# A change to a kernel

A Trainium2 kernel in raw Bass. Each change is traced through the code before it is run; then its result is given, and at the end why.

## The inputs

From the reference program:

~~~python
D_MODEL = 1024
BATCH = 1
SEQ = 256
DEPTH = 2
EPS = 1e-6
ROPE_THETA = 10000.0
D_FF = 2816
GDN_HEADS = 4
GDN_DK = 128
GDN_DV = 128
GDN_CONV = 4
GDN_CHUNK = 64
RET_HEADS = 4
RET_DK = 64
RET_DV = 128
RET_CHUNK = 64
DIL_HEADS = 4
DIL_DH = 128
DIL_PATTERNS = ((128, 1), (512, 4), (2048, 16))
DIFF_HEADS = 4
DIFF_DK = 64
DIFF_DV = 128
Q_BLOCK = 128
GDN_QK_W = GDN_HEADS * GDN_DK
GDN_V_W = GDN_HEADS * GDN_DV
GDN_CONV_W = 2 * GDN_QK_W + GDN_V_W
RET_QK_W = RET_HEADS * RET_DK
RET_V_W = RET_HEADS * RET_DV
IN0_SPLITS = (GDN_CONV_W, GDN_V_W, GDN_HEADS, GDN_HEADS, RET_QK_W, RET_QK_W, RET_V_W, RET_V_W)
IN0_W = sum(IN0_SPLITS)
MIX0_W = GDN_V_W + RET_V_W
DIL_W = DIL_HEADS * DIL_DH
DIFF_QK_W = DIFF_HEADS * 2 * DIFF_DK
DIFF_V_W = DIFF_HEADS * DIFF_DV
IN1_SPLITS = (DIL_W, DIL_W, DIL_W, DIFF_QK_W, DIFF_QK_W, DIFF_V_W)
IN1_W = sum(IN1_SPLITS)
MIX1_W = DIL_W + DIFF_V_W
MEM_LEN = 256
GROUP_WIDTH = D_MODEL // 2
D_MIX = 3 * GROUP_WIDTH
MOBA_HEAD_DIM = 64
def setup_inputs(seed=0):
    out = dict(first_inputs(seed))
    for name, value in second_inputs(seed + 1).items():
        if name != "x":
            out[name + "_2"] = value
    return out
def setup_inputs(seed=0):
    import zlib
    import numpy as np
    out = dict(_drawn_inputs(seed))
    spreads = {}
    factors = {'l0_ffn1_norm': 3.757,
     'l0_gdn_norm': 5.034,
     'l0_ffn2_norm': 6.21,
     'l1_ffn1_norm': 6.699,
     'l1_mix_norm': 3.939,
     'l1_lambda_q1': 5.287,
     'l1_lambda_k1': 7.792,
     'l1_lambda_q2': 4.146,
     'l1_lambda_k2': 7.163,
     'l1_diff_norm': 6.354,
     'l1_ffn2_norm': 8.0,
     'norm_g_2': 4.076,
     'moba_q_norm_2': 8.0,
     'moba_k_norm_2': 8.0,
     'hgrn_lb_logits_2': 3.26,
     'hgrn_o_norm_2': 6.318,
     'mem_norm_g_2': 8.0,
     'mem_q_norm_2': 8.0,
     'mem_k_norm_2': 8.0}
    for name, (base, spread) in spreads.items():
        noise = np.random.default_rng([zlib.crc32(name.encode()), seed]).standard_normal(out[name].shape)
        drawn = base * np.exp(spread * noise) if base else spread * noise
        out[name] = jnp.asarray(drawn.astype(out[name].dtype))
    for name, factor in factors.items():
        out[name] = (out[name] * factor).astype(out[name].dtype)
    return out
~~~

## The kernel

This version passes the check below. Parts that the changes do not touch are left out, as marked.

~~~python
import math
from contextlib import ExitStack
import numpy as np
import concourse.bass as bass
from concourse import mybir
F32 = mybir.dt.float32
F32R = mybir.dt.float32r
I32 = mybir.dt.int32
U32 = mybir.dt.uint32
ALU = mybir.AluOpType
ACT = mybir.ActivationFunctionType
AX = mybir.AxisListType.X
# ... lines 13 to 53 left out
def tables():
# ... lines 55 to 66 left out
    def rope(dim):
# ... lines 68 to 82 left out
    cos64, sin64 = rope(64)
    cos128, sin128 = rope(128)
# ... lines 85 to 125 left out
PAIRS = DC // 2
# ... lines 127 to 163 left out
ATTEND = [("pe", "turn_p", 2), ("pe", "scores", 0), ("pe", "attend", 3), ("act", "p_cols", 2), ("dve", "divide", 1),
          ("dve", "mask_max", 0), ("act", "exp", 0)]
ATTEND_TWO = ATTEND[:4] + [ATTEND[5], ATTEND[4], ATTEND[6]]
SCORES_FIRST = [ATTEND[1], ATTEND[0]] + ATTEND_TWO[2:]
ROPE = [("pe", "swap", 0), ("dve", "rope", 0)]
NORM_ROPE = NORM_COLS + [("pe", "swap", 2), ("dve", "rope", 2)]
# ... lines 170 to 185 left out
    before = RESIDUALS.get(tag)
# ... lines 187 to 196 left out
def norm_steps(tag):
    before = RESIDUALS.get(tag, "")
# ... lines 199 to 201 left out
    if tag in ("ffn1", "ffn3"):
        sums = [("dve", "residual", (before, b)) for b in range(PAIRS)]
        steps = [x for x in steps if x not in sums]
        for b in range(1, PAIRS):
            at_ = steps.index(("dve", "x_lo", (tag, 2 * b - 2)))
            steps.insert(at_, sums[b])
        steps.insert(0, sums[0])
# ... lines 209 to 249 left out
def delta_rounds():
    both = lambda *steps: [(e, k, (*a, t)) for t in range(TILES) for e, k, *a in steps]
# ... lines 252 to 263 left out
    beside = [[("pe", "turn_v", (0,)), ("pe", "turn_v", (1,)), ("dve", "v_beta", (0,)), ("dve", "v_beta", (1,))],
              [("pe", "turn_k", ()), ("dve", "k_decayed", ()), ("pe", "swap", (("r64", 0),)), ("dve", "rope", (("r64", 0),))],
              [("pe", "swap", (("r64", 1),)), ("dve", "q_decayed", ()), ("dve", "rope", (("r64", 1),))],
# ... lines 267 to 300 left out
def paired_heads(l):
# ... lines 302 to 305 left out
    for p in range(4):
# ... lines 307 to 313 left out
        out[b] += pair(p, ("pe", "turn_p"), ("dve", "divide"), ("act", "p_cols"))
# ... lines 315 to 318 left out
    for r in range(4 + 1):
        out[8 + r] += single(r + 2, ("pe", "scores")) + single(r, ("dve", "divide"), ("pe", "turn_p"), ("act", "p_cols"))
# ... lines 321 to 334 left out
    chains[1] = [[x for x in r if x[1] != "cn_lo" or x[2][0] in qk] for r in chains[1]]
    if l == 0:
        load, *stats = mem_norm(1)
        chains += [[[]] * (h + 1) + [[load]]]
    if l:
        chains += [[[]] * (h + 7) + sum(([[("pe", "turn_back", (b,)), ("act", "rows_back", (b,))], []] for b in range(PAIRS)), [])]
    places = [n + r for r in BESIDE_2]
    if l:
        places[:4] = [0, 1, 2, 2]
    panels = panel_list(f"in2_{l}", None, 4)
    panels[-1] = [x for x in panels[-1] if x[1] != "evacuate"]
    out = weave(merge(*chains), halves(panels), places)
    return (out + late_splits(f"in2_{l}") + [("dve", "gate_out", ((f"matt{l}", g),)) for g in (0, 1)]
            + y_splits(l, 8) + y_splits(l, 10))
def late_splits(name):
    n = BASE[name] + N_OF[name]
    return splits(n + 1, n + 2)
def y_splits(l, b):
    return [("act", "y_hi", (l, b)), ("dve", "y_lo", (l, b))]
def splits(*ns):
    return [(e, k, (n,)) for n in ns for e, k in (("act", "split_hi"), ("dve", "split_lo"))]
def row_stats(tag, t):
    return [("act", "sumsq", (tag, t, 0)), ("act", "sumsq", (tag, t, 1)), ("act", "row_rstd", (tag, t))]
def mem_norm(l):
    tag = f"mem{l}"
    return [("pool", "load", (tag,))] + row_stats(tag, 0) + row_stats(tag, 1) + \
        [("dve", "scale", (tag, t)) for t in (0, 1)] + [("pe", "turn_x", (tag, b)) for b in range(PAIRS)]
def all_columns(tag):
    return sum((columns(tag, b) for b in range(PAIRS)), [])
NORM_X = {("pre0", 0): "pool", ("pre0", 1): "dve", ("pre0", 2): "dve", ("pre0", 3): "pool",
          ("pre1", 0): "dve", ("pre1", 1): "dve", ("pre1", 2): "pool", ("pre1", 3): "pool"}
def scaled(tag):
    return [(NORM_X[tag, b], "norm_x", (tag, b)) for b in range(PAIRS)]
def order():
    out = [("pool", "load", ("small",)), ("pool", "zero", ()), ("act", "logs", ())]
    out += [("pe", "turn_gains", ()), ("dve", "gain_cols", ())] + [("pe", "turn_x", ("ffn0", b)) for b in range(3)]
    out += [("pe", "gate_first", (0, 0)), ("pe", "turn_x", ("ffn0", 3))] + [("pe", "gate_first", (0, b)) for b in range(1, PAIRS)]
    for b in range(PAIRS):
        out += columns("ffn0", b) + [("act", "first_hi", (0, b)), ("dve", "first_lo", (0, b))]
    for b in range(PAIRS):
        out += [("act", "first_hi", (1, b)), ("dve", "first_lo", (1, b))] + ([("act", "sq", ("ffn0", b - 1))] if b else [])
    out += [("dve", "keep_x", (0,))] + splits(2) + [("act", "sq", ("ffn0", PAIRS - 1)), ("dve", "first_gate", ())]
    out += [("dve", "keep_x", (b,)) for b in range(1, PAIRS)]
    out += square_sums("ffn0") + [("pool", "load", ("tab1",)), ("act", "wab_hi", ()), ("dve", "wab_lo", ())]
    out += [s for s in ffn_steps(0) if s[1] in UNCOUNTED or s[1] in ("norm_sum", "rstd")] + ffn_tail(0, "mix0")
    out += norm_steps("mix0")
    for p, (product, evacuate, *late) in enumerate(panel_list("in0", None, 0, 6)):
        out.append(("pe", "ab_mm", ()) if p == 1 else product)
        if p == 0:
            out += [("pe", "norm_sum", ("mix0",)), ("act", "rstd", ("mix0",))]
        his, los = [[x for x in late if x[0] == e] for e in ("act", "dve")]
        out += [evacuate] + his + [("act", "tap", (p,))]
        if p == 1:
            out += [("pe", "rstd_rows", ("mix0",)), ("dve", "rstd_cols", ("mix0",)), ("dve", "ab_scale", ()), ("act", "ab_exp", ()),
                    ("dve", "ab", ()), ("act", "softplus", ()), ("dve", "g", ())]
        out += [("dve", "conv", (p - 1,))][:p] + ([("act", "conv_silu", (p - 2,))] if p > 1 else []) + los
    conv_end = [[], [], [("dve", "conv", (5,)), ("act", "cn_sq", (("dq", 0),)), ("act", "conv_silu", (4,)), ("act", "conv_silu", (5,)), ("act", "logs", ())]]
    rest = [[x for x in r if x != ("act", "cn_sq", (("dq", 0),))] for r in delta_rounds()[1:]]
    out += weave(conv_end + rest, halves(panel_list("in0", None, 6)), BESIDE_0)
    out.remove(("act", "evacuate", ("in0", 13)))
    behind = [("dve", "evacuate", ("in0", 10)), ("dve", "half_lo", (BASE["in0"] + 13, 0))]
    out = [x for x in out if x not in behind]
    at_ = out.index(("dve", "base16", (1,))) + 1
    out[at_:at_] = behind
    out += delta_tail() + [("pool", "load", ("tab2",)), ("pool", "load", ("mem0",))]
    out += ffn_steps(1) + ffn_tail(1, "ffn2") + ffn_steps(2) + ffn_tail(2, "mix1") + norm_steps("mix1") + [("dve", "lam_mul", ())]
    first, second, *others = panel_list("in1", None, 0, 4)
    out += first[:1] + [("pe", "norm_sum", ("mix1",)), ("act", "rstd", ("mix1",)), ("pe", "half", ("in1", 1, 0)), ("pe", "half", ("in1", 1, 1))]
    out += first[1:] + second[1:] + [("pe", "lam_sum", ()), ("pe", "rstd_rows", ("mix1",)), ("dve", "rstd_cols", ("mix1",))]
    out += others[0] + [("dve", "ropes_scaled", ()), ("act", "lam_exp", ()), ("dve", "lam", ())] + others[1]
    load, *stats = mem_norm(0)
    out += [s for s in stats if s[1] != "turn_x"]
    turn = lambda name, *gs: [(e, k, ((name, g),)) for g in gs for e, k, _ in ROPE]
    out += weave([[], turn("r64b", 0, 2)], panel_list("in1", None, 4, 6), [0, 1])
    turns = [turn("r64b", 1), turn("r64b", 3) + turn("r128", 0), turn("r128", 1), turn("r128", 2, 3)]
    heads = rounds(SCORES_FIRST, [("dif", h) for h in range(4)])
    pair = lambda *steps: [(e, k, (("fo", g),)) for e, k in steps for g in (0, 1)]
    two = lambda p, *steps: [(e, k, (("dil", h),)) for e, k in steps for h in (2 * p, 2 * p + 1)]
    dilated = [[]] * 5 + [two(0, ("pe", "scores")) + two(0, ("dve", "mask_max"), ("act", "exp")),
                          two(1, ("pe", "scores")) + two(0, ("dve", "divide"), ("pe", "turn_p"), ("act", "p_cols")),
# ... lines 415 to 420 stand in the diff
    out += ffn_steps(3) + ffn_tail(3, "final")
    first, *others = panel_list("mem0")
    out += norm_steps("final") + first
    out += [("pe", "norm_sum", ("final",)), ("act", "rstd", ("final",)), others[0][0]]
    out += [(e, k, a) for b in range(PAIRS) for e, k, a in
            (("dve", "final_x", (2 * b,)), ("dve", "final_x", (2 * b + 1,)), ("act", "sq", ("pre0", b)))] + square_sums("pre0")
    out += others[0][1:]
    for l in range(2):
        if l:
            out += [("pe", "norm_sum", ("pre1",)), ("act", "rstd", ("pre1",))] + others[0] + scaled("pre1") + columns("pre1", 0) + columns("pre1", 1)
        out += others[1]
        if not l:
            out += [("pe", "norm_sum", ("pre0",)), ("act", "rstd", ("pre0",))]
        product, evacuate, *late = others[2]
        out += [product] + ([] if l else scaled("pre0") + columns("pre0", 0) + columns("pre0", 1))
        out += columns(f"pre{l}", 2) + columns(f"pre{l}", 3) + [evacuate] + late
        square, total = [[(e, k, ((f"sk{l}", g),)) for g in (0, 1)] for e, k in (("act", "cn_sq"), ("pe", "cn_sum"))]
        beside = {0: square[:1], 1: total[:1] + square[1:], 2: total[1:] + [("dve", "f_abs", (l,))], 3: []}
        if l == 0:
            beside[1] = beside[1] + [("dve", "angle", ())]
            beside[3] = [("act", "sines", ())]
        out += panel_steps(f"in2_{l}", beside, 0, 4) + [("act", "logs", ())] + last_mixer(l)
        if l == 0:
            turns = [("pe", "turn_x", ("mem1", b)) for b in range(PAIRS)]
            out += panel_steps("out2_0", {1: [("dve", "scale", ("mem1", t)) for t in (0, 1)]}, 0, 4) + turns + all_columns("mem1") + panel_steps("out2_0", None, 4)
            first, *others = panel_list("mem1")
            out += [(e, k, a) for b in range(PAIRS) for e, k, a in (("dve", "residual", ("out2_0", b)), ("act", "sq", ("pre1", b)))]
            out += square_sums("pre1") + late_splits_of("out2_0") + first
        else:
            out += panel_steps("out2_1")
    for t in range(TILES):
        for half in range(2):
            out += [("dve", "last_rows", (t, half)), ("pool", "store", (t, half))]
    return out
ORDER = order()
COUNT_AT = {}
_counts = {}
for _e, _k, _a in ORDER:
    if _k not in UNCOUNTED:
        _counts[_e] = _counts.get(_e, 0) + 1
        assert (_e, _k, _a) not in COUNT_AT, (_e, _k, _a)
        COUNT_AT[_e, _k, _a] = _counts[_e]
def at(engine, kind, *args):
    return COUNT_AT[engine, kind, args]
def build(nc, x_in, mem_in, pos_in, panels, gains, small_in, tab0, tab1, tab2, tab3, out):
    with ExitStack() as ctx:
        def sb(name, shape, dt=F32):
            return ctx.enter_context(nc.sbuf_tensor(name, shape, dt))
        def sem(name):
            return ctx.enter_context(nc.semaphore(name))
        raw = sb("raw", [P, SLOTS, PANEL])
        w_hi = sb("w_hi", [P, SLOTS, PANEL], F32R)
        w_lo = sb("w_lo", [P, SLOTS, PANEL], F32R)
        x = sb("x", [P, DC, SEQ])
        act_two = sb("act_two", [P, 12, 2, SEQ], F32R)
        act_hi, act_lo = act_two[:, :, 0], act_two[:, :, 1]
        g_two = sb("g_two", [P, 4, 2, SEQ], F32R)
        pair = sb("pair", [P, 2048])
        xn = sb("xn", [P, TILES * D])
        q_dec = sb("q_dec", [P, 4, P])[:]
        gain_c = sb("gain_c", [P, DC, len(GAINS)])
        r_b = sb("r_b", [P, SEQ])
        const = sb("const", [P, tab0.shape[1]])
        table = sb("table", [P, TABLE_W])
        small = sb("small", [P, SMALL_W])
        wab_h = sb("wab_h", [P, 64], F32R)
        wab_l = sb("wab_l", [P, 64], F32R)
        ones_r = sb("ones_r", [P, 2, P], F32R)
        stat = sb("stat", [P, 120])
        work = sb("work", [P, WORK])
        ps = ctx.enter_context(nc.psum_tensor("ps", [P, 8, 512], F32))
        gate_x, silu_buf, up_x = xn[:, 1536:2048], pair[:, 512:1024], pair[:, 1536:2048]
        sq = [pair[:, 0:512], pair[:, 512:1024]]
        sq_parts = [[g_two[:, 2 * i + j].rearrange("p a b -> p (a b)") for j in range(2)] for i in range(2)]
        rs = [pair[:, 1024:1536], pair[:, 1536:2048]]
        y32 = xn[:, 0:512]
        def cst(name):
            a, n = PLACES[0][name]
            return const[:, a:a + n]
        def tab(s, name):
# ... lines 501 to 570 left out
        ang, turns = region(5120, SEQ), region(6144, SEQ)
# ... lines 572 to 583 left out
        pe_done, act_done, dve_done, pool_done = (done[e] for e in ("pe", "act", "dve", "pool"))
        act_chain, dve_chain = sem("act_chain"), sem("dve_chain")
# ... lines 586 to 605 left out
        for g in range(4):
            ropes["r128", g] = (cqk[:, 2 * g:2 * g + 2], tab(2, "swap128"), tab(2, "cos128"), tab(2, "sin128"), (3, 7)[g % 2],
# ... lines 608 to 618 left out
        for g in range(2):
# ... lines 620 to 626 left out
            norms["fo", g] = (grid(ps[:, 6 + g], 2), ones, 1 / P, dgain, None, None, 4 + 2 * g, g, ("pe", "attend", ("dif", 2 * g + 1)))
# ... lines 628 to 639 left out
        for h in range(4):
            o = lambda b, j: ps[:, b, SEQ * j:SEQ * (j + 1)]
            col = slice(P * h, P * h + P)
            atts["dil", h] = ([(cqk[:, h], cqk[:, 4 + h])], cv[:, :, col], o(4 + h // 2, h % 2), False, tab(2, "union"),
                              tab(2, "times"), P ** -0.5, ("dve", "rope", ("r128", 3)))
            atts["dif", h] = ([(dqk[0:64, h], dqk[0:64, 4 + h]), (dqk[64:128, h], dqk[64:128, 4 + h])], dv[:, :, col],
                              o(6 + h // 2, h % 2), False, tab(2, "causal"), None, 0.125,
                              ("dve", "rope", ("r64b", 2 + h // 2)))
# ... lines 648 to 650 left out
        for h in range(8):
            r = slice(64 * (h % 2), 64 * (h % 2) + 64)
            for l in range(2):
                atts[f"moba{l}", h] = ([(mo_qk[r, h // 2], mo_qk[r, 4 + h // 2])], mo_v[:, :, 64 * h:64 * h + 64],
                                       ps[r, 6 + h // 4, SEQ * (h // 2 % 2):SEQ * (h // 2 % 2) + SEQ], False, tab(3, "causal"), None, 0.125,
                                       ("dve", "rope", (f"mk{l}", h // 4)))
# ... lines 657 to 664 left out
        def score_bank(unit, m, back=False):
# ... lines 666 to 670 left out
        def turn_bank(unit):
            return 2 if unit[0] == "dif" else 2 + att_index[unit] % 2
# ... lines 673 to 859 left out
        def _(pe):
# ... lines 861 to 931 left out
            def down(slot, parts, first, last, n, bank=0, pieces=range(DC)):
                pe.wait_ge(panel_lo, n + 1)
                for d in pieces:
                    for c in range(2):
                        o = ps[:, bank + d // 2, SEQ * (d % 2):SEQ * (d % 2) + SEQ]
                        ins = three(o, weight(slot, c, P * d, P, D), [a[:, c, :] for a in parts],
                                    first and c == 0 and d % 2 == 0, last and c == 1, True)
                    if last and d % 2 and d < DC - 1:
# ... lines 940 to 942 left out
            def down_rows(slot, parts, first, last, n):
                pe.wait_ge(panel_lo, n + 1)
                for t in range(TILES):
                    for half in range(2):
                        for c in range(2):
                            l = [a[:, c, P * t:P * t + P] for a in parts]
                            ins = three(ps[:, 2 * t + half], l, weight(slot, c, 512 * half, 512, D),
                                        first and c == 0, last and c == 1)
                        if last and (t, half) != (TILES - 1, 1):
# ... lines 952 to 959 left out
            def down_half(f, p, upper, g, quarters, first, last):
                n = BASE[f"ffn{f}"] + p
                for d in range(4):
# ... lines 963 to 967 left out
                    for m, q in enumerate(quarters):
# ... lines 969 to 971 left out
                        ins = pe.matmul(ps[:, bank, 0:SEQ], lo, two[:, 0], start=False, stop=last and m == len(quarters) - 1)
                    if last and d % 2 and bank < 7:
# ... lines 974 to 1011 left out
            def panel(name, k, parts=(0, 1), pieces=range(DC)):
                n = BASE[name] + k
                if name.startswith("out"):
                    last = {("out0", 0): ("cn_use", ("ro", 0)), ("out0", 1): ("cn_use", ("ro", 1)), ("out0", 2): ("cn_use", ("do", 0)), ("out0", 3): ("cn_use", ("do", 1)),
# ... lines 1016 to 1022 left out
                    for l in range(2):
                        last.update({(f"out2_{l}", 0): ("cn_use", (f"ho{l}", 1)), (f"out2_{l}", 2): ("y_lo", l, 2),
                                     (f"out2_{l}", 4): ("y_lo", l, 10)})
                    if (name, k) in last:
                        pe.wait_ge(dve_done, at("dve", *last[name, k]))
# ... lines 1028 to 1110 left out
            def heads(o, lhs, rhs, turn=False):
# ... lines 1112 to 1115 left out
            def cumsum():
# ... lines 1117 to 1121 left out
                for t in range(TILES):
                    ins = heads(ps[:, 2 + t], lambda h: g_col[:, 4 * t + h:4 * t + h + 1].broadcast_to([P, P]), lambda h: up_)
                ins.then_inc(pe_done, 1)
            tok = lambda t: slice(P * t, P * t + P)
            def turn_v(t):
                pe.wait_ge(act_done, at("act", "conv_silu", 5))
                pe.wait_ge(dve_done, at("dve", "pow16_m", t))
                heads(ps[:, 2 + t], lambda h: vc[:, h, tok(t)], None, turn=True).then_inc(pe_done, 1)
            def turn_k():
                pe.wait_ge(dve_done, at("dve", "v_beta", 0))
                heads(ps[:, 2], lambda h: qk[:, 4 + h, tok(0)], None, turn=True).then_inc(pe_done, 1)
            def kk(t):
                pe.wait_ge(dve_done, at("dve", "cn_use", ("dk", 1)))
                heads(ps[:, delta_bank(t, 0)], lambda h: qk[:, 4 + h, tok(t)], lambda h: qk[:, 4 + h, tok(t)]).then_inc(pe_done, 1)
            def turn_a(t):
                pe.wait_ge(dve_done, at("dve", "a_low", t))
                heads(ps[:, delta_bank(t, 1)], lambda h: a_low[:, t, h], None, turn=True).then_inc(pe_done, 1)
            def pow2(t):
                pe.wait_ge(dve_done, at("dve", "base16", t))
                heads(ps[:, delta_bank(t, 0)], lambda h: pw_a4[:, t, h], lambda h: t_mat[:, t, h])
                heads(ps[:, delta_bank(t, 1)], lambda h: t_mat[:, t, h], lambda h: pw_a4[:, t, h]).then_inc(pe_done, 1)
            def pow4(t):
                pe.wait_ge(act_done, at("act", "pow2_n", t))
                pe.wait_ge(dve_done, at("dve", "pow2_a", t))
                heads(ps[:, delta_bank(t, 0)], lambda h: pw_a[:, t, h], lambda h: pw_n[:, t, h])
                heads(ps[:, delta_bank(t, 1)], lambda h: pw_n[:, t, h], lambda h: pw_a[:, t, h])
                heads(ps[:, delta_bank(t, 2)], lambda h: pw_a[:, t, h], lambda h: m_mat[:, t, h]).then_inc(pe_done, 1)
            def pow8(t):
                pe.wait_ge(act_done, at("act", "pow4_n", t))
                pe.wait_ge(dve_done, at("dve", "pow4_a", t))
                heads(ps[:, delta_bank(t, 0)], lambda h: pw_n4[:, t, h], lambda h: pw_a4[:, t, h])
                heads(ps[:, delta_bank(t, 2)], lambda h: pw_a4[:, t, h], lambda h: m_mat[:, t, h]).then_inc(pe_done, 1)
            def pow16(t):
                pe.wait_ge(act_done, at("act", "pow8_a", t))
                pe.wait_ge(dve_done, at("dve", "pow8_m", t))
                heads(ps[:, delta_bank(t, 2)], lambda h: pw_a[:, t, h], lambda h: m_mat[:, t, h]).then_inc(pe_done, 1)
            def turn_m(t):
                pe.wait_ge(dve_done, at("dve", "pow16_m", t))
                heads(ps[:, delta_bank(t, 0)], lambda h: m_mat[:, t, h], None, turn=True).then_inc(pe_done, 1)
            def kq(t):
                pe.wait_ge(act_done, at("act", "decay", t))
                heads(ps[:, 2 + t], lambda h: qk[:, 4 + h, tok(t)], lambda h: qk[:, h, tok(t)]).then_inc(pe_done, 1)
            def double_y(s, t):
# ... lines 1165 to 1170 left out
                heads(ps[:, delta_bank(t, 0)], lambda h: pw_n[:, t, h], lambda h: m_mat[:, t, h]).then_inc(pe_done, 1)
            def turn_again(s, t):
                pe.wait_ge(dve_done, at("dve", "doubled", s - 1, t))
                heads(ps[:, delta_bank(t, 1)], lambda h: m_mat[:, t, h], None, turn=True).then_inc(pe_done, 1)
            def double(s, t):
                pe.wait_ge(act_done, at("act", "t_again" if s else "y", s, t))
                heads(ps[:, delta_bank(t, 1)], lambda h: t_mat[:, t, h], lambda h: pw_a[:, t, h]).then_inc(pe_done, 1)
            def u(t):
# ... lines 1179 to 1182 left out
                heads(ps[:, t], lambda h: m_mat[:, t, h], lambda h: v_beta[:, t, h]).then_inc(pe_done, 1)
            def state_mm():
                pe.wait_ge(act_done, at("act", "v_new", 0))
                heads(ps[:, 0], lambda h: k_dec[:, h], lambda h: v_new[:, 0, h]).then_inc(pe_done, 1)
            def from_state():
                pe.wait_ge(act_done, at("act", "state_copy"))
                heads(ps[:, 1], lambda h: qk[:, 4 + h, tok(1)], lambda h: state[:, h]).then_inc(pe_done, 1)
# ... lines 1190 to 1197 left out
                ins.then_inc(pe_done, 1)
            def ret_scores(h):
                pe.wait_ge(dve_done, at("dve", "rope", ("r64", 1)))
                if h >= 2:
                    pe.wait_ge(dve_done, at("dve", "ret_decay", h - 2))
                r = slice(64 * (h % 2), 64 * (h % 2) + 64)
                q, k = rqk[r, h // 2], rqk[r, 2 + h // 2]
                pe.matmul(ps[:, 2 + h % 2, 0:SEQ], k[:, 0:P], q, start=True, stop=True)
                pe.matmul(ps[:, 2 + h % 2, SEQ:384], k[:, P:SEQ], q[:, P:SEQ], start=True, stop=True).then_inc(pe_done, 1)
            def weighted(o, v0, v1, first, second, full=False):
                pe.matmul(o, v0, first, start=True, stop=False, skip_group_check=True)
                return pe.matmul(o if full else o[:, P:SEQ], v1, second, start=False, stop=True, skip_group_check=True)
            def ret_out(h):
                pe.wait_ge(dve_done, at("dve", "ret_decay", h))
                pe.wait_ge(act_done, at("act", "evacuate", "in0", 13))
                weighted(ps[:, 4 + h // 2, SEQ * (h % 2):SEQ * (h % 2) + SEQ], rv[:, 0, P * h:P * h + P], rv[:, 1, P * h:P * h + P],
                         ret_p[h][:, 0:SEQ], ret_p[h][:, SEQ:384]).then_inc(pe_done, 1)
            def swap(unit):
                values, matrix, _, _, bank, ready = ropes[unit]
                pe.wait_ge(done[ready[0]], at(*ready))
                if rope_index[unit] >= 2:
                    pe.wait_ge(dve_done, at("dve", "rope", rope_list[rope_index[unit] - 2][0]))
                for t_ in ("tab1", "tab2", "tab3"):
                    if unit[0] in {"tab1": ("r64",), "tab2": ("r128", "r64b"), "tab3": ("mq0", "mk0", "mq1", "mk1")}[t_]:
                        pe.wait_ge(loaded[t_], 16)
                if unit[0] == "r64b":
                    pe.wait_ge(dve_done, at("dve", "ropes_scaled"))
                if unit[0] == "r64":
                    pe.wait_ge(dve_done, at("dve", "k_decayed") if unit[1] else at("dve", "v_beta", 1))
                pe.matmul(ps[:, bank], matrix, values, start=True, stop=True).then_inc(pe_done, 1)
            def cn_sum(unit):
                src, ones, _, _, _, _, _, bank, _ = norms[unit]
                pe.wait_ge(act_done, at("act", "cn_sq", unit))
                if unit[0] in ("mq0", "mq1") and unit[1] == 0:
                    pe.wait_ge(dve_done, at("dve", "level_in", int(unit[0][2]), 7))
                if unit[0] == "fo":
                    pe.wait_ge(dve_done, at("dve", "mask_max", ("dil", 3)))
                if unit[0][:2] == "sq":
                    pe.wait_ge(act_done, at("act", "evacuate", "in2_" + unit[0][2], 18 + unit[1]))
                if unit in in_parts:
                    pe.wait_ge(pool_done, at("pool", "cn_lo", unit))
                    one, (hi, lo) = ones_r[:, int(unit[0][0] == "m")], sq_parts[norm_index[unit] % 2]
                    pe.matmul(ps[:, bank], one, hi, start=True, stop=False)
                    pe.matmul(ps[:, bank], one, lo, start=False, stop=True).then_inc(pe_done, 1)
                    return
                pe.matmul(ps[:, bank], ones, sq[norm_index[unit] % 2], start=True, stop=True).then_inc(pe_done, 1)
            def scores(unit):
                maps, _, _, full, _, _, _, ready = atts[unit]
                pe.wait_ge(done[ready[0]], at(*ready))
                i = att_index[unit]
                if unit[0].startswith("moba") and unit[1] < 2:
                    pe.wait_ge(act_done, at("act", "cn_rstd", ("ho" + unit[0][4], 1)))
                back = score_bank(unit, 0, True)
                if i >= back:
                    pe.wait_ge(dve_done, at("dve", "mask_max", att_list[i - back]))
                for m, (q, k) in enumerate(maps):
                    bank = ps[:, score_bank(unit, m)]
                    pe.matmul(bank[:, 0:SEQ if full else P], q[:, 0:P], k if full else k[:, 0:P], start=True, stop=True)
                    a = SEQ if full else P
                    ins = pe.matmul(bank[:, a:a + SEQ], q[:, P:SEQ], k, start=True, stop=True)
                ins.then_inc(pe_done, 1)
            def turn_p(unit):
                i, full = att_index[unit], atts[unit][3]
                pe.wait_ge(dve_done, at("dve", "divide", unit))
                ago = 1 if unit[0] == "dif" or i and att_list[i - 1][0] == "dif" else 2
                if i >= ago:
                    pe.wait_ge(act_done, at("act", "p_cols", att_list[i - ago]))
                p, bank = probs[:, place(unit)[0], place(unit)[1]], ps[:, turn_bank(unit)]
                second = SEQ if full else P
                pe.transpose(bank[:, 0:P], p[:, 0:P], ident)
                pe.transpose(bank[:, P:SEQ], p[:, second:second + P], ident)
                if full:
                    pe.transpose(bank[:, SEQ:384], p[:, P:SEQ], ident)
                    ins = pe.transpose(bank[:, 384:512], p[:, 384:512], ident)
                else:
                    ins = pe.transpose(bank[:, SEQ:384], p[:, second + P:second + SEQ], ident)
                ins.then_inc(pe_done, 1)
            def attend(unit):
                _, v, o, full, *_ = atts[unit]
                i = att_index[unit]
                pe.wait_ge(act_done, at("act", "p_cols", unit))
                if unit in (("dil", 0), ("dil", 2)):
                    pe.wait_ge(act_done, at("act", "evacuate", "in1", 11))
                if unit[0].startswith("moba") and unit[1] == 0:
                    pe.wait_ge(dve_done, at("dve", "cn_use", ("ho" + unit[0][4:], 1)))
                    pe.wait_ge(act_done, at("act", "evacuate", "in2_" + unit[0][4:], 19))
                if unit[0].startswith("matt") and unit[1] % 2 == 0:
                    pe.wait_ge(dve_done, at("dve", "gate_out", ("moba" + unit[0][4:], unit[1] // 2)))
                p = p_t[:, i % 2]
                weighted(o, v[:, 0], v[:, 1], p[:, 0:SEQ], p[:, SEQ:512] if full else p[:, SEQ:384], full).then_inc(pe_done, 1)
            def lam_sum():
                pe.wait_ge(dve_done, at("dve", "lam_mul"))
                pe.matmul(ps[:, 3, 0:2], cst("ones")[0:64, :], lam_c[0:64, 0:2], start=True, stop=True).then_inc(pe_done, 1)
            def diagonal(l):
                pe.wait_ge(act_done, at("act", "k_gate", l))
                for t in range(TILES):
                    ins = heads(ps[:, 6 + t], lambda h: k_g[:, h, tok(t)], lambda h: qh[:, h, tok(t)])
                ins.then_inc(pe_done, 1)
            def level(l, v):
                pe.wait_ge(dve_done, at("dve", "q_level", l, v))
                pe.wait_ge(pool_done, at("pool", "k_level", l, v))
                if v >= 2:
                    pe.wait_ge(dve_done, at("dve", "level_in", l, v - 2))
                k, q = k_l[v % 2], q_l[v % 2]
                if v < 7:
                    for t in range(TILES):
                        ins = heads(ps[:, 2 * (v % 2) + t], lambda h: k[:, h, tok(t)], lambda h: q[:, h, tok(t)])
                else:
                    ins = heads(ps[:, 2], lambda h: k[:, h, tok(0)], lambda h: q[:, h, tok(1)])
                ins.then_inc(pe_done, 1)
            def hgrn_out(l, g):
                pe.wait_ge(dve_done, at("dve", "level_in", l, 7))
                for i in range(2):
                    h, o = 2 * g + i, ps[:, 6 + g, SEQ * i:SEQ * i + SEQ]
                    v0, v1 = ih[:, 0, P * h:P * h + P], ih[:, 1, P * h:P * h + P]
                    pe.matmul(o[:, 0:P], v0, h_s[:, 0, h], start=True, stop=True)
                    pe.matmul(o[:, P:SEQ], v0, h_s01[:, h], start=True, stop=False)
                    ins = pe.matmul(o[:, P:SEQ], v1, h_s[:, 1, h], start=False, stop=True)
                ins.then_inc(pe_done, 1)
            steps("pe", {"ffn": ffn, "up_first": up_first, "ffn_down": ffn_down, "panel": panel, "half": half_panel, "out_part": out_part, "gate_first": gate_first, "turn_gains": turn_gains, "turn_x": turn_x,
                         "turn_back": turn_back, "norm_sum": norm_sum, "rstd_rows": rstd_rows, "ab_mm": ab_mm, "cumsum": cumsum, "turn_v": turn_v,
                         "turn_k": turn_k, "kk": kk, "turn_a": turn_a, "pow2": pow2, "pow4": pow4, "pow8": pow8, "pow16": pow16,
                         "turn_m": turn_m, "kq": kq, "double_y": double_y, "double": double, "turn_again": turn_again, "u": u, "state": state_mm,
                         "from_state": from_state, "delta_out": delta_out, "ret_scores": ret_scores, "ret_out": ret_out,
                         "swap": swap, "cn_sum": cn_sum, "scores": scores, "turn_p": turn_p, "attend": attend,
                         "lam_sum": lam_sum, "diagonal": diagonal, "level": level, "hgrn_out": hgrn_out})
        @block.scalar
        def _(act):
            chained = [0]
            def step(ins):
                chained[0] += 1
                ins.then_inc(act_chain, 1)
                act.wait_ge(act_chain, chained[0])
            def split_hi(n, j=None, step_=0):
                s = n % SLOTS
                act.wait_ge(panel_loaded[s], 16 * loads_of(n))
                if n >= SLOTS:
                    act.wait_ge(panel_used, of(j, n - SLOTS + 1, step_))
                nc.scalar.activation(w_hi[:, s], raw[:, s], ACT.Copy).then_inc(panel_hi, 1)
            def half_hi(n, part):
                s, h = n % SLOTS, PANEL // 2
                if part == 0:
                    act.wait_ge(panel_loaded[s], 16 * loads_of(n))
                    act.wait_ge(panel_used, n - SLOTS + 1)
                c = slice(h * part, h * part + h)
                nc.scalar.activation(w_hi[:, s, c], raw[:, s, c], ACT.Copy).then_inc(panel_hi if part else upper_hi, 1)
            def first_hi_(n, b):
                c = slice(QUARTER * b, QUARTER * b + QUARTER)
                act.wait_ge(first_loaded[n][b], 16)
                nc.scalar.activation(w_hi[:, n, c], raw[:, n, c], ACT.Copy).then_inc(first_hi if b < PAIRS - 1 else panel_hi, 1)
            def ffn(f):
                b, c = BASE[f"ffn{f}"], f * UPS
                for p in range(FFN_LOOP):
                    kind, i = FFN_PARTS[p]
                    split_hi(b + p + SLOTS)
                    if kind == "gate":
                        act.wait_ge(gate_scaled, c + i + 1)
                        nc.scalar.activation(silu_buf, gate_x, ACT.Silu).then_inc(silu_done, 1)
                logs_and_exps()
            def again_hi(f, k):
                p = next(p for p, part in enumerate(FFN_PARTS) if AGAIN.get(part) == k)
                act.wait_ge(panel_used, BASE[f"ffn{f}"] + p + 1)
                kept = grid(g_kept[:, 2 * k - 2:2 * k].rearrange("p a b -> p (a b)"), 4)
                nc.scalar.activation(blocks_again(k)[:, :, 0], kept, ACT.Copy).then_inc(act_done, 1)
            def wab_hi():
                act.wait_ge(loaded["small"], 16)
# ... lines 1364 to 1557 left out
        def _(dve):
# ... lines 1559 to 1779 left out
            def rope(unit):
# ... lines 1781 to 1802 left out
            def gate_out(unit):
                gate, bank, last = gates[unit]
                dve.wait_ge(pe_done, at("pe", "attend", last))
# ... lines 1806 to 1830 left out
            def divide(unit):
# ... lines 1832 to 1859 left out
            def angle():
# ... lines 1861 to 1864 left out
                for to, quarter in ((sin_a, 0.0), (cos_a, 0.25)):
                    step(ts(turns, ang, 1 / (2 * math.pi), quarter, ALU.mult, ALU.add))
                    step(ts(turns, turns, MAGIC, None, ALU.add))
                    step(ts(turns, turns, MAGIC, None, ALU.subtract))
                    step(stt(to, turns, -TWO_PI[0], ang, ALU.mult, ALU.add))
                    step(stt(to, turns, -TWO_PI[1], to, ALU.mult, ALU.add))
                    step(stt(to, turns, -TWO_PI[2], to, ALU.mult, ALU.add))
# ... lines 1872 to 1940 left out
            steps("dve", {"again_lo": again_lo, "first_lo": first_lo_, "half_lo": half_lo, "late_lo": late_lo, "split_lo": split_lo, "ffn": ffn, "wab_lo": wab_lo, "gain_cols": gain_cols, "keep_x": keep_x, "first_gate": first_gate,
# ... lines 1942 to 1947 left out
                          "doubled": doubled, "v_less": v_less, "ret_decay": ret_decay, "rope": rope, "cn_use": cn_use,
                          "gate_out": gate_out, "y_lo": y_lo, "mask_max": mask_max, "divide": divide, "lam_mul": lam_mul, "lam": lam,
# ... lines 1950 to 2009 left out
~~~

## The check

Each version is built for the chip and then run in the instruction-level simulator with its race detector on. The run must end, and the outputs must be finite and agree with the reference within bounds. A version can fail by a data race, a semaphore race, a deadlock, NaN or inf, wrong values, a read of memory that it has not written, or a refusal by the build. The simulator fills memory that was never written with NaN and refuses most reads of bytes that still belong to an earlier tile.

## Change 1, to the kernel above

~~~diff
--- before.py
+++ after.py
@@ -415,6 +415,9 @@
                           pair(("pe", "cn_sum")) + two(0, ("pe", "attend")) + two(1, ("dve", "mask_max"), ("act", "exp")),
                           two(1, ("dve", "divide"), ("pe", "turn_p"), ("act", "p_cols")), two(1, ("pe", "attend"))]
     norms = [pair(("act", "cn_sq")), pair(("act", "cn_rstd")), pair(("dve", "cn_use")), [("dve", "gate_out", (("dil", 0),))]]
+    last = ("dve", "divide", (("dif", 3),))
+    heads = [[x for x in r if x != last] for r in heads]
+    turns[3].insert(0, last)
     out += weave(merge(heads, dilated, turns, [[]] * 6 + norms), halves(panel_list("in1", None, 6)), BESIDE_1)
     out += late_splits("in1") + [("dve", "gate_out", (("dil", 1),))]
     out += [("pool", "load", ("tab3",)), ("pool", "load", ("pos",))] + panel_steps("out1")
~~~

### Trace

1. The diff, in order.
 - `last = ("dve", "divide", (("dif", 3),))` names one DVE step on the `probs` region of unit dif 3.
 - `heads = [[x for x in r if x != last] for r in heads]` takes it out of its round.
 - `turns[3].insert(0, last)` puts it in front of `turn("r128", 2, 3)`. No shape, bank or semaphore is renamed; `COUNT_AT` is recounted from `ORDER`.

2. Where does the step sit before and after? `ATTEND_TWO` is turn_p 2, scores 0, attend 3, p_cols 2, mask_max 0, divide 1, exp 0. `SCORES_FIRST` moves scores to the front. With the numbers taken as round lags, dif 3 has scores, mask_max and exp in round 3, divide in round 4, turn_p in round 5 and attend in round 6. The divide therefore moves from round 4 to round 3, behind heads[3] and the empty dilated[3].

3. DVE order by hand.
 - Old: mask_max dif3, divide dif2, rope r128/2, rope r128/3, then divide dif3.
 - New: mask_max dif3, divide dif2, divide dif3, rope r128/2, rope r128/3.
 - Panel steps are woven between rounds in both. The step still appears once, so the uniqueness assert and the `at(...)` lookups hold.

4. Can the earlier divide hang? It needs exp dif3, which stands in heads[3] on ACT behind p_cols dif1. That needs turn_p dif1 on PE, which waits divide dif1 from round 2. The swaps of r128/2 and r128/3 wait for the ropes two entries earlier, r128/0 and r128/1, from rounds 1 and 2. Even a wait on turn_p dif2 inside the divide would meet only PE work fed by earlier DVE steps. No printed cycle results.

5. Are the divide's inputs ready? `exp` for dif3 precedes it and `lam` is made much earlier, with `others[1]`. The body of `divide` is left out, so its own wait lines cannot be checked. `turn_p` keeps `pe.wait_ge(dve_done, at("dve", "divide", unit))`, now with a smaller count. Dif 3's probabilities still precede their reader.

6. Did any other access lean on the larger count? PE work in heads[5] is turn_p dif3, then attend dif2. For dif 2, `o(6 + h // 2, h % 2)` gives bank 7, columns 0 to 255. The r128 units take `(3, 7)[g % 2]`, so r128/3 swaps into bank 7: `pe.matmul(ps[:, bank], matrix, values, ...)`. Its rope takes that product out on DVE. Attend dif2 and rope r128/3 thus share bank 7.

7. What orders them before the change? `attend` waits only for p_cols dif2; its other waits name dil, moba and matt. p_cols dif2 follows turn_p dif2, which waits divide dif2, and that precedes rope r128/3 on DVE. This chain does not cover the rope. The preceding PE step, turn_p dif3, waited for divide dif3, counted after rope r128/3. That wait held the PE queue and covered bank 7.

8. After the change, divide dif3's count is below those of both r128 ropes. Turn_p dif3 can pass with rope r128/3 pending, and attend dif2 can then write bank 7. The dilated scores wait for rope r128/3, but they stand in dilated[5], behind heads[5] on PE. Being on PE after swap r128/3 orders only the two PE writes, not the DVE read.

9. Could a woven panel product restore the order? A product waits `panel_lo`. Passing code pairs evacuation of in0 10 with `half_lo` of in0 13, so splits run three panels ahead, and rounds 3 to 5 lie among half panels. A split behind rope r128/3 would then feed a product too late. `BESIDE_1`, `weave` and the evacuation waits are left out, so a wait there cannot be excluded; none is printed.

10. What would the overlap mean? The Trainium skill on PSUM says a TensorE write and a VectorE read of one bank and quadrant at the same time raise a collision, and its rule is to semaphore-guard PSUM by bank and quadrant. Both accesses span all quadrants of bank 7, and the written columns 0 to 255 are also data that the rope reads.

11. Bank 3 is used by rope r128/2. Turn_p for dif stays in bank 2, and the dilated turns come behind scores that wait for rope r128/3, so that bank closes.

12. The forecast is an unordered PE write against a DVE read in bank 7. Wrong rotated keys would be its consequence, but the race is met first. The remaining doubt is an unprinted wait among the woven panels.

Verdict before the run: it fails with a data race (chance of passing: 14 in 100).

### Result

The version failed with a data race.

~~~text
PsumBankConflict: PSUM bank conflict (core 0): DVE READ(ps) and the earlier PE WRITE(ps) both use PSUM bank 7, partitions 0-31, and nothing orders them: the earlier instruction is PE instruction #4925 and engine DVE is only synchronized with PE instructions through #4867.
Prior Instruction I-6172 :  PE Matmult out=[dt.float32@ps_set+3712:[[4096, 128], [1, 128]]] in=[dt.float32@work_set+6400:[[15408, 128], [1, 128]], dt.float32@work_set+3840:[[15408, 128], [1, 128]]] start_tensor_calc=False stop_tensor_calc=True tile_size=(128, 128) tile_position=(0, 0)  update:S[pe_done]++1
Current Instruction I-14844 : DVE TensorTensor wait:S[pe_done]>=89 out=[dt.float32@xn_set+512:[[2048, 128], [1, 512]]] in=[dt.float32@ps_set+3584:[[4096, 128], [1, 512]], dt.float32@table_set+2048:[[2944, 128], [0, 2], [1, 256]]] op=AluOpType.mult  update:S[dve_chain]++1
~~~

## Trying a fix

Steps 6 to 8 found this. Offset 3712 is 7 × 512 + 128: `attend` of dif 2, PE #4925. The DVE read at 3584 is rope r128/3, synchronized only through #4867. That `attend` itself must wait for this rope, so the early divide can stay.

~~~diff
--- before.py
+++ after.py
@@ -1280,4 +1280,6 @@
                 i = att_index[unit]
                 pe.wait_ge(act_done, at("act", "p_cols", unit))
+                if unit == ("dif", 2):
+                    pe.wait_ge(dve_done, at("dve", "rope", ("r128", 3)))
                 if unit in (("dil", 0), ("dil", 2)):
                     pe.wait_ge(act_done, at("act", "evacuate", "in1", 11))
~~~

The wait puts both matmuls of dif 2, and dif 3's behind them, after the rope's read of bank 7. The rope needs its swap, which PE issued two rounds earlier, and the old divide wait already held PE past this rope, so no cycle is expected. What remains is an unprinted buffer or woven panel that also leaned on the larger divide count. The printed waits of `turn_p` and the dilated scores cover their banks, so that risk is small. Chance of passing: 88 in 100.

The patched version passed the check.

The run confirms that the added wait in `attend` orders the reported pair and that the check finds no second fault behind it; the patched version was not run on a chip. That the read is rope r128/3 rests partly on the left-out body of `rope`, and the pass bears it out. The patch cures the fault and keeps the early divide. The wait need not stand in `attend` itself: `turn_p` of dif 3, which PE issues before it, could carry it instead.

## Why change 1 failed

The rule is that a PE write that follows a DVE read of the same PSUM bank and quadrant must be ordered behind that read, by a wait of its own or by another wait that already gives the order. Before the change, the divide's place behind the rope on DVE gave it by way of `turn_p`, one PE step ahead of the attend.

A chip could be harmed too: the Trainium skill on PSUM says such an overlap raises a collision and spoils reads, and an earlier attend would overwrite the rope's input (not run).

The trace in hindsight. The cause was reached: steps 6 to 8 hold and decide the case.

Steps 8 and 9 rested in part on unprinted lines: the order inside `merge` and the distance of three panels between split and product. The failing run settles step 9's doubt: no woven wait ordered the pair. Step 5's open wait lines in `divide` did not decide the case, and the patched version passed with the divide where the change put it.

To carry over. When a step on an in-order engine is moved earlier, list the waits that use its count and check which other accesses, here a PSUM bank reused by a later matmul, were ordered only because that count stood behind them.
